# Hybrid attention block with two gated branches, output projection and residual norm

A Trainium2 kernel in Tile, and a series of changes to it. Each change is traced through the code, then its result is given.

The kernel normalizes and transposes `x` into a high and a low part, `uh` and `ul`, and multiplies them by weight chunks that `stream_gen` loads, splits and projects one after another. A loop of `NU + 2` steps runs 24 attention units in a pipeline: `qk_part` and `norm_part` for unit `s`, `t_part` for unit `s - 1` and `pv_part` for unit `s - 2`. `fill` places pieces of the weight stream between these parts, and `drain_to` forces a chunk to be finished. Matmuls write eight PSUM banks under the tags `mm`, `s`, `t` and `o`, while most intermediate results share the 14 slots of the tag `s4`. Semaphores and slot releases are derived from the tile accesses, so a tile that takes over a slot waits for every access to the tile that held it.

## The inputs

The reference program's inputs, by name, type and shape:

~~~text
x: float32 [1, 512, 1024]
norm_pre: float32 [1, 1024]
w_in: float32 [1, 1024, 5912]
cmp_pe_k: float32 [1, 32, 64]
cmp_w1_k: float32 [1, 32, 64, 128]
cmp_w2_k: float32 [1, 128, 64]
cmp_pe_v: float32 [1, 32, 64]
cmp_w1_v: float32 [1, 32, 64, 128]
cmp_w2_v: float32 [1, 128, 64]
w_branch_a: float32 [1, 512, 1024]
w_branch_b: float32 [1, 512, 1024]
w_o: float32 [1, 1024, 1024]
norm_post: float32 [1, 1024]
~~~

## The kernel

This version passes the check below.

~~~python
from contextlib import ExitStack
import numpy as np
import concourse.bass as bass
import concourse.tile as tile
from concourse import mybir
from concourse.masks import make_identity
from concourse._compat import with_exitstack
F32 = mybir.dt.float32
F32R = mybir.dt.float32r
AF = mybir.ActivationFunctionType
ALU = mybir.AluOpType
PSUM = bass.MemoryType.PSUM
T = 512
D = 1024
HD = 64
KT = D // 128
NT = T // 128
G, P = 2, 4
NB = 31
BIG = 1.0e30
EPS = 1e-6
C_QA, C_KC, C_KS, C_VS, C_KW, C_VW = 0, 512, 768, 896, 1024, 1152
C_ZA, C_QB, C_KB, C_VB, C_ZB, C_MG = 1304, 1816, 2328, 2840, 3352, 3864
SLOPES = [float(s) for s in (2.0 ** (-8.0 * np.arange(1, 17) / 16)).astype(np.float32)]
SL_A, SL_B = SLOPES[0::2], SLOPES[1::2]
PO = [0, 128, 384, 768]
TO = {0: 0, 2: 512, 3: 768, 1: 1024}
TQ0 = {0: 0, 1: 1, 2: 2, 3: 2}
@with_exitstack
def hybrid_block(ctx, tc, x, norm_pre, w_in, pe_k, w1_k, w2_k, pe_v, w1_v, w2_v,
                 w_a, w_b, w_o, norm_post, out):
    nc = tc.nc
    x, out = x[0], out[0]
    norm_pre, norm_post = norm_pre[0], norm_post[0]
    w_in, w_a, w_b, w_o = w_in[0], w_a[0], w_b[0], w_o[0]
    pe = {"k": pe_k[0], "v": pe_v[0]}
    w1 = {"k": w1_k[0], "v": w1_v[0]}
    w2 = {"k": w2_k[0], "v": w2_v[0]}
    act, dve, pool, pe_eng = nc.scalar, nc.vector, nc.gpsimd, nc.tensor
    def enter(**kw):
        return ctx.enter_context(tc.tile_pool(**kw))
    const = enter(name="const", bufs=1)
    wraw = enter(name="wraw", bufs=2)
    wspl = enter(name="wspl", bufs=3)
    psum = enter(name="psum", bufs=2, space=PSUM)
    s4 = enter(name="s4", bufs=14)
    zp = enter(name="zp", bufs=4)
    small = enter(name="small", bufs=2)
    def ps(tag, name):
        return psum.tile([128, 512], F32, tag=tag, name=name)
    def s4tile(name):
        return s4.tile([128, 1024], F32R, tag="s4", name=name)
    mm = pe_eng.matmul
    def f(ap):
        return ap.bitcast(F32)
    def bc_row(v):
        return bass.AP(tensor=v.tensor, offset=v.offset, ap=[[0, 128], [1, D]])
    uh = const.tile([128, KT, T], F32R, name="uh")
    ul = const.tile([128, KT, T], F32R, name="ul")
    ident = const.tile([128, 128], F32, name="ident")
    make_identity(nc, ident)
    neghalf = const.tile([128, 1], F32, name="neghalf")
    pool.memset(neghalf, -0.5)
    def cols(c0, n):
        return w_in[:, c0:c0 + n].rearrange("(k p) c -> p k c", p=128)
    class Chunk:
        def __init__(self, name, load, pieces, gen):
            self.name, self.load, self.pieces, self.gen = name, load, pieces, gen
            self.raw, self.slots = None, {}
        def do_load(self):
            if self.raw is None:
                self.raw = wraw.tile([128, 2048], F32, tag="raw", name="raw_" + self.name)
                self.load(self.raw)
        def split_pieces(self, s):
            def get():
                if s not in self.slots:
                    self.slots[s] = wspl.tile([128, 4096 // 2], F32R, tag="ws", name=f"ws_{self.name}_{s}")
                return self.slots[s]
            res = []
            for fn in self.pieces(s):
                def go(fn=fn):
                    src, hi, lo = fn(self.raw, get())
                    act.activation(hi, src, AF.Copy)
                    dve.tensor_tensor(lo, src, f(hi), op=ALU.subtract)
                res.append(go)
            return res
    def std_pieces(s):
        def piece(k0):
            def fn(raw, slot):
                r = raw.rearrange("p (k c) -> p k c", k=8)[:, k0:k0 + 2, s * 128:(s + 1) * 128]
                v = slot.rearrange("p (h k c) -> p h k c", h=2, k=8)
                return r, v[:, 0, k0:k0 + 2], v[:, 1, k0:k0 + 2]
            return fn
        return [piece(k) for k in range(0, 8, 2)]
    def half_pieces(n):
        kk = 1024 // n
        def pieces(s):
            def piece(k):
                def fn(raw, slot):
                    r = raw.rearrange("p (k c) -> p k c", c=n)[:, s * kk + k]
                    v = slot.rearrange("p (h k c) -> p h k c", h=2, c=n)
                    return r, v[:, 0, k], v[:, 1, k]
                return fn
            return [piece(k) for k in range(kk)]
        return pieces
    def pair_pieces(s):
        def piece(k0):
            def fn(raw, slot):
                r = raw.rearrange("p (k g c) -> p k g c", k=8, g=2)[:, k0:k0 + 2, :, s * 64:(s + 1) * 64]
                v = slot.rearrange("p (h k g c) -> p h k g c", h=2, k=8, g=2)
                return r, v[:, 0, k0:k0 + 2], v[:, 1, k0:k0 + 2]
            return fn
        return [piece(k) for k in range(0, 8, 2)]
    def w1_pieces(s):
        def piece(k0):
            def fn(raw, slot):
                r = raw.rearrange("p (l e) -> p l e", l=16)[:, 8 * s + k0:8 * s + k0 + 2]
                v = slot.rearrange("p (l h e) -> p l h e", l=8, h=2)
                return r, v[:, k0:k0 + 2, 0], v[:, k0:k0 + 2, 1]
            return fn
        return [piece(k) for k in range(0, 8, 2)]
    def proj(slot, dst, kts=range(KT), rh=None, rl=None):
        rh, rl = rh or (lambda k: uh[:, k]), rl or (lambda k: ul[:, k])
        v = slot.rearrange("p (h k c) -> p h k c", h=2, k=8)
        kts = list(kts)
        for n, k in enumerate(kts):
            mm(dst, v[:, 0, k], rh(n), start=(n == 0), stop=False)
            mm(dst, v[:, 0, k], rl(n), start=False, stop=False)
            mm(dst, v[:, 1, k], rh(n), start=False, stop=(n == len(kts) - 1))
            yield 0.65
    def std_gen(name, evac):
        def gen(ch):
            for s in range(2):
                pt = ps("mm", f"mm_{name}_{s}")
                yield from proj(ch.slots[s], pt)
                evac(s, pt)
                yield "slot"
        return gen
    def load_std(c0):
        def load(raw):
            nc.sync.dma_start(raw.rearrange("p (k c) -> p k c", k=8), cols(c0, 256))
        return load
    def load_two(c0, c1):
        def load(raw):
            r = raw.rearrange("p (k g c) -> p k g c", k=8, g=2)
            nc.sync.dma_start(r[:, :, 0], cols(c0, 128))
            nc.sync.dma_start(r[:, :, 1], cols(c1, 128))
        return load
    qs, kst, klo, vst, zs, zpair = {}, {}, {}, {}, {}, {}
    def evac_q(name):
        def evac(pt):
            t = s4tile("q_" + name)
            qs[name] = t
            v = t.rearrange("p (s q) -> p s q", s=2)
            act.activation(v[0:64, 0], pt[0:64], AF.Copy, scale=-0.125)
            act.activation(v[64:128, 1], pt[64:128], AF.Copy, scale=-0.125)
            dve.scalar_tensor_tensor(v[64:128, 0], pt[0:64], -0.125, f(v[0:64, 0]),
                                     op0=ALU.mult, op1=ALU.subtract)
            dve.scalar_tensor_tensor(v[0:64, 1], pt[64:128], -0.125, f(v[64:128, 1]),
                                     op0=ALU.mult, op1=ALU.subtract)
        return evac
    def evac_k(name):
        def evac(pt):
            t = s4tile("k_" + name)
            l = small.tile([128, T], F32R, tag="klo", bufs=4, name="klo_" + name)
            kst[name], klo[name] = t, l
            v = t.rearrange("p (s q) -> p s q", s=2)
            act.activation(v[0:64, 0], pt[0:64], AF.Copy)
            act.activation(v[64:128, 1], pt[64:128], AF.Copy)
            dve.tensor_tensor(l[0:64], pt[0:64], f(v[0:64, 0]), op=ALU.subtract)
            dve.tensor_tensor(l[64:128], pt[64:128], f(v[64:128, 1]), op=ALU.subtract)
            dve.tensor_copy(v[64:128, 0], v[0:64, 0])
            dve.tensor_copy(v[0:64, 1], v[64:128, 1])
        return evac
    def evac_z(idx):
        def evac(pt):
            sg = small.tile([128, T], F32, tag="ev", name=f"sg_{idx}")
            act.activation(sg, pt, AF.Tanh, scale=0.5)
            if idx % 2 == 0:
                zpair[0] = zp.tile([128, 1024], F32, tag="z", name=f"z_{idx}")
            z = zpair[0][:, (idx % 2) * 512:(idx % 2) * 512 + 512]
            zs[idx] = z
            dve.scalar_tensor_tensor(z, sg, 1.0, pt, op0=ALU.add, op1=ALU.mult)
        return evac
    def run(g):
        for _ in g:
            pass
    k2T = {}
    def evac_c(kv):
        def evac(pt):
            t = early.tile([128, 2, 256], F32, name="k2T_" + kv)
            k2T[kv] = t
            v = pt.rearrange("p (t r) -> p t r", r=2)
            act.activation(t[0:64, 0], v[0:64, :, 0], AF.Copy)
            dve.tensor_copy(t[64:128, 0], v[0:64, :, 1])
            act.activation(t[0:64, 1], v[64:128, :, 0], AF.Copy)
            dve.tensor_copy(t[64:128, 1], v[64:128, :, 1])
        return evac
    def w1_gen(kv):
        def gen(ch):
            bh, bl = blk[kv]
            pt = ps("mm", "mm_w1_" + kv)
            for s in range(2):
                v = ch.slots[s].rearrange("p (l e) -> p l e", l=8)
                for l in range(8):
                    lp = 8 * s + l
                    mm(pt[:62, 0:256], bh[:, lp], v[:, l], start=(lp == 0), stop=False)
                    mm(pt[:62, 0:256], bl[:, lp], v[:, l], start=False, stop=(lp == 15))
                    yield 0.22
                yield "slot"
            compress_tail(kv, pt)
        return gen
    def load_w1(kv):
        def load(raw):
            nc.sync.dma_start(raw.rearrange("p (l e) -> p l e", l=16),
                              w1[kv].rearrange("(l r) d e -> (r d) l e", r=2))
        return load
    def vb_gen(c):
        def gen(ch):
            banks = [ps("mm", f"mm_vb{c}_{b}") for b in range(2)]
            for s in range(2):
                v = ch.slots[s].rearrange("p (h k c) -> p h k c", h=2, k=4)
                for tt in range(NT):
                    o = banks[tt // 2][:, (tt % 2) * 256:(tt % 2) * 256 + 256]
                    a = slice(tt * 128, tt * 128 + 128)
                    for k in range(4):
                        kk = 4 * s + k
                        first = s == 0 and k == 0 and tt % 2 == 0
                        last = s == 1 and k == 3 and tt % 2 == 1
                        mm(o, uh[:, kk, a], v[:, 0, k], start=first, stop=False, skip_group_check=True)
                        mm(o, uh[:, kk, a], v[:, 1, k], start=False, stop=False, skip_group_check=True)
                        mm(o, ul[:, kk, a], v[:, 0, k], start=False, stop=last, skip_group_check=True)
                        if k % 2 == 1:
                            yield 0.65
                    if s == 1 and tt % 2 == 1:
                        b = tt // 2
                        src = banks[b].rearrange("p (t h d) -> p t h d", t=2, h=4)
                        for hp in range(2):
                            key = f"b{2 * c + hp}"
                            if b == 0:
                                vst[key] = s4tile("v_" + key)
                            dst = vst[key].rearrange("p (t h w d) -> p t h w d", t=4, h=2, w=2)
                            for t2 in range(2):
                                hi = dst[:, 2 * b + t2, :, 0]
                                act.activation(hi, src[:, t2, 2 * hp:2 * hp + 2], AF.Copy)
                                dve.tensor_tensor(dst[:, 2 * b + t2, :, 1], src[:, t2, 2 * hp:2 * hp + 2],
                                                  f(hi), op=ALU.subtract)
                yield "slot"
        return gen
    def load_pair(c0, c):
        def load(raw):
            r = raw.rearrange("p (k g c) -> p k g c", k=8, g=2)
            for g in range(G):
                nc.sync.dma_start(r[:, :, g], cols(c0 + g * 256 + c * 128, 128))
        return load
    def two_evacs(a, b):
        return lambda s, pt: (a, b)[s](pt)
    mst, mparts, ysp, gtile = {}, {}, {}, {}
    def load_ab(c):
        def load(raw):
            r = raw.rearrange("p (k c) -> p k c", k=8)
            wa = w_a[:, c * 256:c * 256 + 256].rearrange("(g k d) c -> g d k c", g=2, k=4)
            for g in range(2):
                nc.sync.dma_start(r[g * 64:(g + 1) * 64, 0:4], wa[g])
            nc.sync.dma_start(r[:, 4:8], w_b[:, c * 256:c * 256 + 256].rearrange("(k p) c -> p k c", p=128))
        return load
    def gate_evac(which, c):
        def evac(s, pt):
            if s == 0:
                gtile[which] = s4.tile([128, 1024], F32, tag="s4", name=f"g{which}_{c}")
            g = gtile[which][:, s * 512:(s + 1) * 512]
            act.activation(g, pt, AF.Tanh, scale=0.5)
            mparts[which, 2 * c + s] = g
        return evac
    def ab_gen(c):
        def gen(ch):
            for s in range(2):
                m = 2 * c + s
                pa = ps("s", f"pa_{m}")
                yield from proj(ch.slots[s], pa, range(0, 4),
                                lambda n: ysp["a", n][:, 0:512], lambda n: ysp["a", n][:, 512:1024])
                pb = ps("t", f"pb_{m}")
                yield from proj(ch.slots[s], pb, range(4, 8),
                                lambda n: ysp["b", n][:, 0:512], lambda n: ysp["b", n][:, 512:1024])
                ga, gb = mparts["a", m], mparts["b", m]
                dve.scalar_tensor_tensor(ga, ga, 1.0, pa, op0=ALU.add, op1=ALU.mult)
                dve.scalar_tensor_tensor(gb, gb, 1.0, pb, op0=ALU.add, op1=ALU.mult)
                pool.tensor_tensor(ga, ga, gb, op=ALU.add)
                if m < 4:
                    t = zp.tile([128, 1024], F32R, tag="z", name=f"m_{m}")
                else:
                    t = (s4 if m < 6 else mp).tile([128, 1024], F32R, tag="s4" if m < 6 else f"m{m}", name=f"m_{m}")
                t = t.rearrange("p (h q) -> p h q", h=2)
                mst[m] = t
                act.activation(t[:, 0], ga, AF.Copy)
                dve.tensor_tensor(t[:, 1], ga, f(t[:, 0]), op=ALU.subtract)
                yield "slot"
        return gen
    def load_wo(n, h):
        def load(raw):
            nc.sync.dma_start(raw.rearrange("p (k c) -> p k c", k=4),
                              w_o[h * 512:(h + 1) * 512, n * 512:(n + 1) * 512]
                              .rearrange("(k p) c -> p k c", p=128))
        return load
    def sel(ch, a, b):
        return Chunk(ch, a, std_pieces, b)
    early_chunks = [
        sel("kcvc", load_std(C_KC), std_gen("kcvc", two_evacs(evac_c("k"), evac_c("v")))),
        sel("ksw", load_two(C_KS, C_KW), std_gen("ksw", two_evacs(evac_k("ks"), evac_k("kw")))),
    ]
    for kv in "kv":
        early_chunks.append(Chunk("w1" + kv, load_w1(kv), w1_pieces, w1_gen(kv)))
    for c in range(2):
        early_chunks.append(Chunk(f"qa{c}", load_pair(C_QA, c), pair_pieces,
                                  std_gen(f"qa{c}", two_evacs(evac_q(f"a{2 * c}"), evac_q(f"a{2 * c + 1}")))))
    za = [Chunk(f"za{c}", load_pair(C_ZA, c), pair_pieces,
                std_gen(f"za{c}", two_evacs(evac_z(2 * c), evac_z(2 * c + 1)))) for c in range(2)]
    zb = [sel(f"zb{c}", load_std(C_ZB + 256 * c),
              std_gen(f"zb{c}", two_evacs(evac_z(4 + 2 * c), evac_z(5 + 2 * c)))) for c in range(2)]
    vb = [Chunk(f"vb{c}", load_std(C_VB + 256 * c), half_pieces(256), vb_gen(c)) for c in range(2)]
    qkb = [sel(f"qkb{t}", load_two(C_QB + 128 * t, C_KB + 128 * t),
               std_gen(f"qkb{t}", two_evacs(evac_q(f"b{t}"), evac_k(f"b{t}")))) for t in range(4)]
    fill_chunks = [za[0], za[1], vb[0], vb[1], zb[0], qkb[0], zb[1], qkb[1], qkb[2], qkb[3]]
    ga = [sel(f"ga{c}", load_std(C_MG + 256 * c), std_gen(f"ga{c}", gate_evac("a", c))) for c in range(4)]
    gb = [sel(f"gb{c}", load_std(C_MG + D + 256 * c), std_gen(f"gb{c}", gate_evac("b", c))) for c in range(4)]
    ab = [sel(f"ab{c}", load_ab(c), ab_gen(c)) for c in range(4)]
    merge_chunks = [ga[0], gb[0], ga[1], gb[1], ab[0], ga[2], gb[2], ab[1], ga[3], gb[3], ab[2], ab[3]]
    wo0_banks = []
    wo1 = {}
    def wo0_gen(h):
        def gen(ch):
            for s in range(2):
                v = ch.slots[s].rearrange("p (h k c) -> p h k c", h=2, k=2)
                for k in range(2):
                    kk = 4 * h + 2 * s + k
                    for tt in range(NT):
                        if kk == 0:
                            wo0_banks.append(ps("st"[tt // 2], f"wo0_{tt}"))
                        a = slice(tt * 128, tt * 128 + 128)
                        o = wo0_banks[tt]
                        mm(o, mst[kk][:, 0, a], v[:, 0, k], start=(kk == 0), stop=False)
                        mm(o, mst[kk][:, 0, a], v[:, 1, k], start=False, stop=False)
                        mm(o, mst[kk][:, 1, a], v[:, 0, k], start=False, stop=(kk == KT - 1))
                        yield 0.65
                yield "slot"
        return gen
    def wo1_gen(h):
        def gen(ch):
            wo1[h] = (ch.slots[0], ch.slots[1])
            yield 0.0
        return gen
    end_chunks = [Chunk(f"wo0{h}", load_wo(0, h), half_pieces(512), wo0_gen(h)) for h in range(2)]
    stream = early_chunks + fill_chunks + merge_chunks + end_chunks
    pos = {c.name: i for i, c in enumerate(stream)}
    state = {"done": -1, "spent": 0.0}
    def stream_gen():
        for i, ch in enumerate(stream):
            for j in (i, i + 1, i + 2):
                if j < len(stream) and (j <= i + 1 or True):
                    if j == i + 2:
                        continue
                    stream[j].do_load()
            nxt = stream[i + 1] if i + 1 < len(stream) else None
            todo = nxt.split_pieces(0) if nxt else []
            s = 0
            for y in ch.gen(ch):
                if y == "slot":
                    for go in todo:
                        go()
                    todo = []
                    if s == 0 and nxt:
                        todo = nxt.split_pieces(1)
                    s += 1
                else:
                    yield y
                    if todo:
                        todo.pop(0)()
            if i + 2 < len(stream):
                stream[i + 2].do_load()
            state["done"] = i
            yield 0.0
    sg = stream_gen()
    def fill(us):
        while us > 0 and (state["done"] < pos["gb1"] or state.get("open")):
            try:
                c = next(sg)
                us -= c
                state["spent"] += c
            except StopIteration:
                return
    def drain_to(name):
        while state["done"] < pos[name]:
            try:
                state["spent"] += next(sg)
            except StopIteration:
                return
    early_cm = tc.tile_pool(name="early", bufs=1)
    early = early_cm.__enter__()
    def rstd_of(ss, r, eps):
        dve.tensor_scalar(r, ss, 1.0 / D, eps, op0=ALU.mult, op1=ALU.add)
        pool.tensor_tensor(r, r, neghalf, op=ALU.pow)
    warm = const.tile([128, 1], F32, name="warm")
    act.activation(warm, neghalf, AF.Exp)
    xt = [early.tile([128, D], F32, name=f"x_{tt}") for tt in range(NT)]
    npre = s4.tile([128, D], F32, tag="s4", name="npre")
    ra = early.tile([128, KT, 280], F32, name="ra")
    wa_hl = early.tile([128, 2, KT, 280], F32R, name="wa_hl")
    gates = const.tile([128, NT, 24], F32, name="gates")
    def load_x(tt, parts=1):
        w = D // parts
        for c in range(0, D, w):
            nc.sync.dma_start(xt[tt][:, c:c + w], x[tt * 128:(tt + 1) * 128, c:c + w])
    def load_ra(h):
        k = slice(4 * h, 4 * h + 4)
        nc.sync.dma_start(ra[:, k, 0:128], cols(C_VS, 128)[:, k])
        nc.sync.dma_start(ra[:, k, 128:280], cols(C_VW, 152)[:, k])
    load_x(0, 2)
    nc.sync.dma_start(npre, bc_row(norm_pre))
    load_x(1)
    load_ra(0)
    load_ra(1)
    load_x(2)
    load_x(3)
    stream[0].do_load()
    cvt = {}
    for kv in "kv":
        t = s4.tile([128, 1024], F32, tag="s4", name="cv_" + kv)
        cvt[kv] = t
        nc.sync.dma_start(t[0:16, 0:128], pe[kv].rearrange("(l r) d -> l (r d)", r=2))
        for i in range(2 if kv == "k" else 1):
            nc.sync.dma_start(t[:, 128 + 64 * i:192 + 64 * i], w2[kv])
    rs, up, sss = {}, {}, {}
    def x_stats(tt, parts=1):
        sq = s4.tile([128, D], F32, tag="s4", name=f"sq_{tt}")
        ss = early.tile([128, 2], F32, name=f"ss_{tt}")
        rs[tt] = early.tile([128, 1], F32, name=f"rs_{tt}")
        w = D // parts
        for n in range(parts):
            act.activation(sq[:, n * w:n * w + w], xt[tt][:, n * w:n * w + w], AF.Square, accum_out=ss[:, n:n + 1])
        sss[tt] = ss
        if parts == 2:
            dve.tensor_tensor(ss[:, 0:1], ss[:, 0:1], ss[:, 1:2], op=ALU.add)
            x_stats_r(tt)
    def x_stats_act(tt):
        x_stats(tt)
    def x_stats_r(tt):
        rstd_of(sss[tt][:, 0:1], rs[tt], EPS)
    def x_scale(tt, h):
        c = slice(512 * h, 512 * h + 512)
        dve.scalar_tensor_tensor(xt[tt][:, c], xt[tt][:, c], rs[tt], npre[:, c], op0=ALU.mult, op1=ALU.mult)
    def x_transpose(tt, h):
        pt = ps("to"[h], f"ut_{tt}_{h}")
        for k in range(4):
            kk = 4 * h + k
            pe_eng.transpose(pt[:, k * 128:(k + 1) * 128], xt[tt][:, kk * 128:(kk + 1) * 128], ident)
        hi = uh[:, 4 * h:4 * h + 4, tt * 128:tt * 128 + 128]
        up[tt, h] = (pt.rearrange("p (k t) -> p k t", k=4), hi)
        act.activation(hi, up[tt, h][0], AF.Copy)
    def x_low(tt, h):
        pv, hi = up[tt, h]
        dve.tensor_tensor(ul[:, 4 * h:4 * h + 4, tt * 128:tt * 128 + 128], pv, f(hi), op=ALU.subtract)
    def wa_hi(k):
        act.activation(wa_hl[:, 0, k:k + 2], ra[:, k:k + 2], AF.Copy)
    def wa_lo(k):
        dve.tensor_tensor(wa_hl[:, 1, k:k + 2], ra[:, k:k + 2], f(wa_hl[:, 0, k:k + 2]), op=ALU.subtract)
    vst["slc"], vst["win"] = s4tile("v_slc"), s4tile("v_win")
    apt = {}
    def a_mm(tt, parts):
        a = slice(tt * 128, tt * 128 + 128)
        if tt not in apt:
            apt[tt] = ps("s", f"pa_{tt}")
        pt = apt[tt]
        for n in parts:
            u, h = ((uh, 0), (ul, 0), (uh, 1))[n]
            for k in range(KT):
                mm(pt[:, 0:280], u[:, k, a], wa_hl[:, h, k], start=(n == 0 and k == 0), stop=(n == 2 and k == KT - 1))
    def a_views(tt):
        for n, key in enumerate(("slc", "win")):
            dst = vst[key].rearrange("p (t h w d) -> p t h w d", t=4, h=2, w=2)
            yield apt[tt][:, n * 128:(n + 1) * 128].rearrange("p (h d) -> p h d", h=2), dst[:, tt, :, 0], dst[:, tt, :, 1]
    def a_evac_act(tt):
        for src, hi, lo in a_views(tt):
            act.activation(hi, src, AF.Copy)
        act.activation(gates[:, tt], apt[tt][:, 256:280], AF.Tanh, scale=0.5)
        pool.tensor_scalar(gates[:, tt], gates[:, tt], 0.5, 0.5, op0=ALU.mult, op1=ALU.add)
    def a_evac_dve(tt):
        for src, hi, lo in a_views(tt):
            dve.tensor_tensor(lo, src, f(hi), op=ALU.subtract)
    first = [p for sl in range(2) for p in stream[0].split_pieces(sl)]
    both = (0, 1)
    wt = ps("mm", "warmup")
    def keep_warm(n):
        for _ in range(n):
            mm(wt[:, 0:128], ident, ident, start=True, stop=True)
    with tc.manual_schedule():
        keep_warm(13)
        x_stats(0, 2)
        for h in both:
            x_scale(0, h)
        for h in both:
            x_transpose(0, h)
        keep_warm(8)
        wa_hi(0)
        x_stats_act(1)
        for h in both:
            x_low(0, h)
        wa_lo(0)
        x_stats_r(1)
        wa_hi(2)
        wa_hi(4)
        wa_hi(6)
        for h in both:
            x_scale(1, h)
        a_mm(0, (0, 1))
        wa_lo(2)
        wa_lo(4)
        wa_lo(6)
        for h in both:
            x_transpose(1, h)
        x_stats_act(2)
        a_mm(0, (2,))
        for h in both:
            x_low(1, h)
        x_stats_r(2)
        x_stats_act(3)
        for h in both:
            x_scale(2, h)
        x_stats_r(3)
        a_mm(1, (0, 1, 2))
        for h in both:
            x_transpose(2, h)
        a_evac_act(0)
        a_evac_dve(0)
        for h in both:
            x_low(2, h)
        for h in both:
            x_scale(3, h)
        a_mm(2, (0, 1))
        for h in both:
            x_transpose(3, h)
        for h in both:
            x_low(3, h)
        a_mm(2, (2,))
        a_evac_act(1)
        a_evac_dve(1)
        a_mm(3, (0, 1, 2))
        for p in first[:4]:
            p()
        a_evac_act(2)
        a_evac_dve(2)
        for p in first[4:]:
            p()
        a_evac_act(3)
        a_evac_dve(3)
    early_cm.__exit__(None, None, None)
    early_cm = tc.tile_pool(name="early2", bufs=1)
    early = early_cm.__enter__()
    kcsl = s4tile("kcsl")
    kcs = kcsl[:, 0:448].rearrange("p (g c) -> p g c", g=2)
    kcl = kcsl[:, 448:896].rearrange("p (g c) -> p g c", g=2)
    pool.memset(f(kcs), 0.0)
    pool.memset(f(kcl), 0.0)
    vcs = const.tile([128, 2, 128], F32R, name="vcs")
    blk, pe2, w2t = {}, {}, {}
    for kv in "kv":
        t = cvt[kv]
        w2t[kv] = t[:, 128:256].rearrange("p (a b) -> p a b", a=2)
        pt = ps("t", "ps_pe_" + kv)
        pe_eng.transpose(pt[:, 0:16], t[0:16, 0:128], ident[0:16, 0:16])
        pe2[kv] = t[:, 256:272]
        dve.tensor_copy(pe2[kv], pt[:, 0:16])
    def build_blocks(kv):
        b = early.tile([128, 16, 62], F32, tag="blk", bufs=2, name="blk_" + kv)
        bh = early.tile([128, 16, 62], F32R, name="blkh_" + kv)
        bl = early.tile([128, 16, 62], F32R, name="blkl_" + kv)
        src = k2T[kv].rearrange("p g (n l) -> p l g n", l=8)
        for h in range(2):
            o = b[:, 8 * h:8 * h + 8].rearrange("p l (g n) -> p l g n", g=2)
            dve.tensor_tensor(o, src[:, :, :, h:h + NB],
                              pe2[kv][:, 8 * h:8 * h + 8, None, None].to_broadcast([128, 8, 2, NB]), op=ALU.add)
        act.activation(bh, b, AF.Copy)
        dve.tensor_tensor(bl, b, f(bh), op=ALU.subtract)
        blk[kv] = (bh, bl)
    def compress_tail(kv, pt):
        h0 = early.tile([62, 128], F32, name="h0_" + kv)
        h1 = early.tile([62, 128], F32, name="h1_" + kv)
        act.activation(h0, pt[:62, 0:128], AF.Copy)
        dve.tensor_tensor(h0, pt[:62, 128:256], h0, op=ALU.add)
        act.activation(h1, h0, AF.Tanh, scale=0.5)
        dve.scalar_tensor_tensor(h0, h1, 1.0, h0, op0=ALU.add, op1=ALU.mult)
        ph = ps("t", "ph_" + kv)
        pe_eng.transpose(ph[:, 0:62], h0, ident[0:62, 0:62])
        if kv == "k":
            hT = early.tile([128, 62], F32, name="hT")
            dve.tensor_scalar(hT, ph[:, 0:62], 0.5, None, op0=ALU.mult)
            pk = ps("t", "pk")
            mm(pk[:, 0:62], w2t["k"].rearrange("p a b -> p (a b)"), hT, start=True, stop=True)
            src = pk[:, 0:62].rearrange("p (g n) -> p g n", g=2)
            act.activation(kcs[:, :, 96:96 + NB], src, AF.Copy)
            dve.tensor_tensor(kcl[:, :, 96:96 + NB], src, f(kcs[:, :, 96:96 + NB]), op=ALU.subtract)
        else:
            hr = early.tile([128, 2, 4, 32], F32, name="hr")
            pool.memset(hr, 0.0)
            src = ph[:, 0:62].rearrange("p (g n) -> p g n", g=2)
            for r4 in range(4):
                dve.tensor_scalar(hr[:, :, r4, 0:NB], src, 0.5, None, op0=ALU.mult)
            pv = ps("t", "pv")
            for g in range(G):
                mm(pv[:, g * 64:(g + 1) * 64], hr[:, g].rearrange("p a b -> p (a b)"), w2t["v"][:, 0],
                   start=True, stop=True)
            src = pv[:, 0:128].rearrange("p (g d) -> p g d", g=2)
            act.activation(vcs[:, :, 0:64], src, AF.Copy)
            dve.tensor_tensor(vcs[:, :, 64:128], src, f(vcs[:, :, 0:64]), op=ALU.subtract)
    drain_to("kcvc")
    build_blocks("k")
    build_blocks("v")
    drain_to("qa1")
    early_cm.__exit__(None, None, None)
    att_cm = tc.tile_pool(name="att", bufs=1)
    att = att_cm.__enter__()
    dbase = att.tile([128, T], F32, name="dbase")
    pool.iota(dbase, pattern=[[-1, T]], base=384, channel_multiplier=1, allow_small_or_imprecise_dtypes=True)
    pool.affine_select(out=dbase, in_=dbase, pattern=[[-1, T]], compare_op=ALU.is_ge, fill=BIG,
                       base=384, channel_multiplier=1)
    distc = att.tile([128, NT, 32], F32, name="distc")
    pool.iota(distc, pattern=[[128, NT], [-16, 32]], base=-31, channel_multiplier=1,
              allow_small_or_imprecise_dtypes=True)
    pool.affine_select(out=distc, in_=distc, pattern=[[128, NT], [-16, 32]], compare_op=ALU.is_ge, fill=BIG,
                       base=-31, channel_multiplier=1)
    pool.memset(distc[:, :, NB:32], BIG)
    pth = [att.tile([128, 1408], F32R, name=f"pth{i}") for i in range(2)]
    ptl = [att.tile([128, 1408], F32R, name=f"ptl{i}") for i in range(2)]
    for t in pth + ptl:
        pool.memset(f(t[:, TO[3]:TO[3] + 128]), 0.0)
    pch, pcl, csc = {}, {}, {}
    def cmp_scores(g):
        sp = ps("s", f"sc_{g}")
        r = slice(64 * g, 64 * g + 64)
        for p in range(P):
            q = qs[f"a{p}"][:, g * 512:g * 512 + 512]
            w = slice(96 - 32 * p, 224 - 32 * p)
            mm(sp, kcs[:, g, w], q, start=(p == 0), stop=False)
            mm(sp, kcl[r, g, w], q[r], start=False, stop=(p == P - 1))
        both = s4.tile([128, 1024], F32, tag="s4", name=f"sc_{g}")
        bias, sc = both[:, 0:512], both[:, 512:1024]
        b = bias.rearrange("p (i h n) -> p i h n", i=4, h=4)
        for p in range(P):
            pool.tensor_scalar(b[:, :, p], distc, SL_A[4 * g + p], None, op0=ALU.mult)
        s3 = sc.rearrange("p (a n) -> p a n", n=32)
        act.activation(sc, sp, AF.Copy)
        tp = ps("t", f"scT_{g}")
        for i in range(NT):
            pe_eng.transpose(tp[:, i * 128:(i + 1) * 128], sc[:, i * 128:(i + 1) * 128], ident)
        dve.tensor_tensor(sc, tp, bias, op=ALU.add)
        st = small.tile([128, 2, 16], F32, tag="cst", name=f"cst_{g}")
        dve.tensor_reduce(st[:, 0], s3, axis=mybir.AxisListType.X, op=ALU.min)
        dve.tensor_scalar(st[:, 0], st[:, 0], 1e20, None, op0=ALU.min)
        dve.tensor_tensor(s3, s3, st[:, 0, :, None].to_broadcast([128, 16, 32]), op=ALU.subtract)
        act.activation(sc, sc, AF.Exp, scale=-1.0)
        dve.tensor_reduce(st[:, 1], s3, axis=mybir.AxisListType.X, op=ALU.add)
        dve.tensor_scalar(st[:, 1], st[:, 1], 1e-30, None, op0=ALU.max)
        dve.reciprocal(st[:, 1], st[:, 1])
        dve.tensor_tensor(st[:, 1].rearrange("p (i h) -> p i h", i=4), st[:, 1].rearrange("p (i h) -> p i h", i=4),
                          gates[:, :, 4 * g:4 * g + 4], op=ALU.mult)
        dve.tensor_tensor(s3, s3, st[:, 1, :, None].to_broadcast([128, 16, 32]), op=ALU.mult)
        csc[g] = sc
    def cmp_transpose(g):
        sc = csc[g]
        tp = ps("t", f"tc_{g}")
        for i in range(NT):
            pe_eng.transpose(tp[:, i * 128:(i + 1) * 128], sc[:, i * 128:(i + 1) * 128], ident)
        h = att.tile([128, T], F32R, name=f"pch_{g}")
        l = att.tile([128, T], F32R, name=f"pcl_{g}")
        act.activation(h, tp, AF.Copy)
        dve.tensor_tensor(l, tp, f(h), op=ALU.subtract)
        pch[g], pcl[g] = h, l
    biases = {}
    def bias_of(key, slope):
        if key not in biases:
            t = att.tile([128, T], F32, tag="bias", bufs=2, name=f"bias_{key}")
            pool.tensor_scalar(t, dbase, slope, None, op0=ALU.mult)
            biases.clear()
            biases[key] = t
        return biases[key]
    pstate = {}
    def qk_part(u, i):
        un = units[u]
        if i == NT - 1:
            pt_ = att.tile([128, 1280], F32, tag="p", bufs=2, name=f"p_{u}")
            st = small.tile([128, 2, 4], F32, tag="st", bufs=3, name=f"st_{u}")
            pstate[u] = (pt_, st, bias_of(un["bias"], un["slope"]))
        pt_, st, bias = pstate[u]
        n = 128 * (i + 1)
        nn = max(n, 256)
        h = un["half"]
        r = slice(64 * h, 64 * h + 64)
        sp = ps("s", f"s_{u}_{i}")
        q = qs[un["q"]][:, h * 512 + i * 128:h * 512 + i * 128 + 128]
        mm(sp[:, 0:nn], q, kst[un["k"]][:, h * 512:h * 512 + nn], start=True, stop=False)
        mm(sp[:, 0:nn], q[r], klo[un["k"]][r, 0:nn], start=False, stop=True)
        pp = pt_[:, PO[i]:PO[i] + n]
        dve.tensor_tensor_reduce(pp, sp[:, 0:n], bias[:, 384 - 128 * i:512], 1.0, 3.0e38, ALU.add, ALU.min,
                                 st[:, 0, i:i + 1])
        act.activation(pp, pp, AF.Exp, bias=st[:, 0, i:i + 1], scale=-1.0, accum_out=st[:, 1, i:i + 1])
    def norm_part(u):
        un = units[u]
        pt_, st, _ = pstate[u]
        r = st[:, 1]
        dve.tensor_scalar(r, r, 1e-30, None, op0=ALU.max)
        dve.reciprocal(r, r)
        if un["gate"] is not None:
            dve.tensor_tensor(r, r, gates[:, :, un["gate"]], op=ALU.mult)
        for i in range(NT - 1, -1, -1):
            pp = pt_[:, PO[i]:PO[i] + 128 * (i + 1)]
            (dve if i >= 2 else pool).tensor_scalar(pp, pp, st[:, 1, i:i + 1], None, op0=ALU.mult)
    def t_part(u, bank):
        pt_ = pstate[u][0]
        h, l = pth[u % 2], ptl[u % 2]
        tp = ps("t", f"t_{u}_{bank}")
        if bank == 0:
            blocks, c0 = [(0, i) for i in range(4)], TO[0]
        elif bank == 1:
            blocks, c0 = [(3, 3), (1, 1), (1, 2), (1, 3)], TO[3] + 128
        else:
            blocks, c0 = [(2, 2), (2, 3)], TO[2]
        n = 128 * len(blocks)
        for b, (j, i) in enumerate(blocks):
            pe_eng.transpose(tp[:, b * 128:(b + 1) * 128], pt_[:, PO[i] + 128 * j:PO[i] + 128 * j + 128], ident)
        act.activation(h[:, c0:c0 + n], tp[:, 0:n], AF.Copy)
        dve.tensor_tensor(l[:, c0:c0 + n], tp[:, 0:n], f(h[:, c0:c0 + n]), op=ALU.subtract)
    ostate = {}
    def pv_part(u):
        un = units[u]
        first, last = un["first"], un["last"]
        if first:
            ostate["o"] = ps("o", f"o_{u}")
            if un["cmp"] is not None:
                g, p = un["cmp"]
                r = slice(32 * p, 32 * p + 32)
                mm(ostate["o"], vcs[r, g], pch[g][r], start=True, stop=False, tile_position=(32 * p, 0))
                mm(ostate["o"], vcs[r, g], pcl[g][r], start=False, stop=False, tile_position=(32 * p, 0))
                first = False
        o = ostate["o"]
        h, l = pth[u % 2], ptl[u % 2]
        vn, vh = un["v"]
        v = vst[vn].rearrange("p (t h w) -> p t h w", t=4, h=2)
        for j in range(NT):
            q0 = TQ0[j]
            n = 512 - 128 * q0
            mm(o[:, q0 * 128:512], v[:, j, vh], h[:, TO[j]:TO[j] + n], start=(first and j == 0), stop=False)
            mm(o[:, q0 * 128:512], v[:, j, vh], l[:, TO[j]:TO[j] + n], start=False, stop=(last and j == 3))
        if last:
            zt, half = un["z"]
            mine, other = slice(64 * half, 64 * half + 64), slice(64 - 64 * half, 128 - 64 * half)
            t = small.tile([128, T], F32, tag="ev", name=f"ot_{u}")
            act.activation(t[mine], o[other], AF.Copy, scale=0.5)
            dve.scalar_tensor_tensor(t[mine], o[mine], 0.5, t[mine], op0=ALU.mult, op1=ALU.add)
            pool.tensor_tensor(zs[zt][mine], t[mine], zs[zt][mine], op=ALU.mult)
            if half == 1 and zt >= 4:
                split_y(zt - 4)
                split_y(zt)
    def split_y(zt):
        br, n = ("a", zt) if zt < 4 else ("b", zt - 4)
        y = s4tile(f"ys_{br}{n}")
        ysp[br, n] = y
        act.activation(y[:, 0:512], zs[zt], AF.Copy)
        dve.tensor_tensor(y[:, 512:1024], zs[zt], f(y[:, 0:512]), op=ALU.subtract)
    units = []
    for p in range(P):
        for g in range(G):
            for b, kk in ((1, "s"), (2, "w")):
                units.append(dict(q=f"a{p}", half=g, k="k" + kk, v=({"s": "slc", "w": "win"}[kk], g),
                                  slope=SL_A[4 * g + p], bias=f"a{g}{p}", gate=8 * b + 4 * g + p,
                                  cmp=(g, p), first=b == 1, last=b == 2, z=(p, g)))
    NA = len(units)
    for hb in range(8):
        t, h = divmod(hb, 2)
        units.append(dict(q=f"b{t}", half=h, k=f"b{t}", v=(f"b{t}", h), slope=SL_B[hb], bias=f"b{hb}",
                          gate=None, cmp=None, first=True, last=True, z=(4 + t, h)))
    NU = len(units)
    state["spent"] = 0.0
    cmp_scores(0)
    def need(u):
        if u >= NA and (u - NA) % 2 == 0:
            drain_to(f"qkb{(u - NA) // 2}")
    total = sum(10.4 for c in stream[pos["za0"]:pos["gb1"] + 1])
    for s in range(NU + 2):
        f3 = max(0.0, total - state["spent"]) / (NU + 2 - s) / 3
        if s < NU:
            need(s)
            qk_part(s, 3)
            qk_part(s, 2)
        fill(f3)
        if s < NU:
            qk_part(s, 1)
            qk_part(s, 0)
            norm_part(s)
        if s == 0:
            cmp_scores(1)
        if s in (1, 2):
            cmp_transpose(s - 1)
        fill(f3)
        if 0 <= s - 2:
            pv_part(s - 2)
        if 0 <= s - 1 < NU:
            t_part(s - 1, 0)
            t_part(s - 1, 1)
        fill(f3)
        if 0 <= s - 1 < NU:
            t_part(s - 1, 2)
    att_cm.__exit__(None, None, None)
    mp = enter(name="mp", bufs=1)
    npost = mp.tile([128, D], F32, name="npost")
    nc.scalar.dma_start(npost, bc_row(norm_post))
    wo1h = mp.tile([128, 2, KT, 512], F32R, name="wo1h")
    run(sg)
    for h in range(2):
        raw = wraw.tile([128, 2048], F32, tag="raw", name=f"raw_wo1{h}")
        load_wo(1, h)(raw)
        r = raw.rearrange("p (k c) -> p k c", k=4)
        for k in range(4):
            act.activation(wo1h[:, 0, 4 * h + k], r[:, k], AF.Copy)
            dve.tensor_tensor(wo1h[:, 1, 4 * h + k], r[:, k], f(wo1h[:, 0, 4 * h + k]), op=ALU.subtract)
    for tt in range(NT):
        a = slice(tt * 128, tt * 128 + 128)
        two = wraw.tile([128, 2048], F32, tag="raw", name=f"xr_{tt}")
        xr = two[:, 0:D]
        nc.sync.dma_start(xr, x[a])
        ss = small.tile([128, 4], F32, tag="ss", name=f"sso_{tt}")
        r = ss[:, 3:4]
        scaled = []
        for n in range(2):
            if n == 0:
                o = wo0_banks[tt]
            else:
                o = ps(("mm", "o")[tt % 2], f"wo1_{tt}")
                for k in range(KT):
                    mm(o, mst[k][:, 0, a], wo1h[:, 0, k], start=(k == 0), stop=False)
                    mm(o, mst[k][:, 0, a], wo1h[:, 1, k], start=False, stop=False)
                    mm(o, mst[k][:, 1, a], wo1h[:, 0, k], start=False, stop=(k == KT - 1))
            sq = small.tile([128, T], F32, tag="ev", name=f"sqo_{tt}_{n}")
            act.activation(sq, o, AF.Square, accum_out=ss[:, n:n + 1])
            t = two[:, D + n * 512:D + n * 512 + 512]
            dve.tensor_tensor(t, o, npost[:, n * 512:n * 512 + 512], op=ALU.mult)
            scaled.append(t)
            if n == 0:
                dve.tensor_scalar(ss[:, 2:3], ss[:, 0:1], 1.0 / D, 4.0 * EPS, op0=ALU.mult, op1=ALU.add)
        dve.scalar_tensor_tensor(r, ss[:, 1:2], 1.0 / D, ss[:, 2:3], op0=ALU.mult, op1=ALU.add)
        pool.tensor_tensor(r, r, neghalf, op=ALU.pow)
        for n in range(2):
            c = slice(n * 512, n * 512 + 512)
            dve.scalar_tensor_tensor(xr[:, c], scaled[n], r, xr[:, c], op0=ALU.mult, op1=ALU.add)
            nc.sync.dma_start(out[a, c], xr[:, c])
_INS = ['x', 'norm_pre', 'w_in', 'cmp_pe_k', 'cmp_w1_k', 'cmp_w2_k', 'cmp_pe_v', 'cmp_w1_v', 'cmp_w2_v',
        'w_branch_a', 'w_branch_b', 'w_o', 'norm_post']
_OUTS = [((1, 512, 1024), 'float32')]
def kernel(**inputs):
    import numpy as _np
    import concourse.bacc as _bacc
    import concourse.tile as _tile
    from concourse import mybir as _mybir
    from concourse.bass_utils import run_bass_kernel_spmd as _run
    nc = _bacc.Bacc("TRN2", target_bir_lowering=False, num_devices=1)
    arrays, args = {}, []
    for name in _INS:
        a = _np.ascontiguousarray(inputs[name])
        arrays[f"in_{name}_dram"] = a
        args.append(nc.dram_tensor(f"in_{name}_dram", a.shape, _mybir.dt.from_np(a.dtype), kind="ExternalInput").ap())
    for i, (shape, dtype) in enumerate(_OUTS):
        dt = _mybir.dt.from_np(_np.dtype(dtype))
        args.append(nc.dram_tensor(f"out_{i}_dram", shape, dt, kind="ExternalOutput").ap())
    with _tile.TileContext(nc) as tc:
        hybrid_block(tc, *args)
    r = _run(nc, [arrays], core_ids=[0])
    got = tuple(r.results[0][f"out_{i}_dram"] for i in range(len(_OUTS)))
    return got[0]
~~~

## The check

Each version is built for the chip and then run in the instruction-level simulator with its race detector on. The run must end, and the outputs must be finite and agree with the reference within bounds. A version can fail by a data race (a PSUM bank conflict among them), a semaphore race, a deadlock, NaN or inf, wrong values, a read of memory that it has not written, or a refusal by the build. The simulator fills memory that was never written with NaN and refuses most reads of bytes that still belong to an earlier tile. Tile gives a tile its slot at its first write; tiles of one tag take their slots in the order in which the code first writes them, while other ready work may be reordered; a deadlock over slots is found when the kernel is built.

## Change 1, to the kernel above

~~~diff
--- before.py
+++ after.py
@@ -352,7 +352,7 @@
     end_chunks = [Chunk(f"wo0{h}", load_wo(0, h), half_pieces(512), wo0_gen(h)) for h in range(2)]
     stream = early_chunks + fill_chunks + merge_chunks + end_chunks
     pos = {c.name: i for i, c in enumerate(stream)}
-    state = {"done": -1, "spent": 0.0}
+    state = {"done": -1}
     def stream_gen():
         for i, ch in enumerate(stream):
             for j in (i, i + 1, i + 2):
@@ -383,15 +383,13 @@
     def fill(us):
         while us > 0 and (state["done"] < pos["gb1"] or state.get("open")):
             try:
-                c = next(sg)
-                us -= c
-                state["spent"] += c
+                us -= next(sg)
             except StopIteration:
                 return
     def drain_to(name):
         while state["done"] < pos[name]:
             try:
-                state["spent"] += next(sg)
+                next(sg)
             except StopIteration:
                 return
     early_cm = tc.tile_pool(name="early", bufs=1)
@@ -402,7 +400,7 @@
     warm = const.tile([128, 1], F32, name="warm")
     act.activation(warm, neghalf, AF.Exp)
     xt = [early.tile([128, D], F32, name=f"x_{tt}") for tt in range(NT)]
-    npre = s4.tile([128, D], F32, tag="s4", name="npre")
+    npre = early.tile([128, D], F32, name="npre")
     ra = early.tile([128, KT, 280], F32, name="ra")
     wa_hl = early.tile([128, 2, KT, 280], F32R, name="wa_hl")
     gates = const.tile([128, NT, 24], F32, name="gates")
@@ -555,9 +553,8 @@
     early_cm.__exit__(None, None, None)
     early_cm = tc.tile_pool(name="early2", bufs=1)
     early = early_cm.__enter__()
-    kcsl = s4tile("kcsl")
-    kcs = kcsl[:, 0:448].rearrange("p (g c) -> p g c", g=2)
-    kcl = kcsl[:, 448:896].rearrange("p (g c) -> p g c", g=2)
+    kcs = const.tile([128, 2, 32], F32R, name="kcs")
+    kcl = const.tile([128, 2, 32], F32R, name="kcl")
     pool.memset(f(kcs), 0.0)
     pool.memset(f(kcl), 0.0)
     vcs = const.tile([128, 2, 128], F32R, name="vcs")
@@ -596,8 +593,8 @@
             pk = ps("t", "pk")
             mm(pk[:, 0:62], w2t["k"].rearrange("p a b -> p (a b)"), hT, start=True, stop=True)
             src = pk[:, 0:62].rearrange("p (g n) -> p g n", g=2)
-            act.activation(kcs[:, :, 96:96 + NB], src, AF.Copy)
-            dve.tensor_tensor(kcl[:, :, 96:96 + NB], src, f(kcs[:, :, 96:96 + NB]), op=ALU.subtract)
+            act.activation(kcs[:, :, 0:NB], src, AF.Copy)
+            dve.tensor_tensor(kcl[:, :, 0:NB], src, f(kcs[:, :, 0:NB]), op=ALU.subtract)
         else:
             hr = early.tile([128, 2, 4, 32], F32, name="hr")
             pool.memset(hr, 0.0)
@@ -636,22 +633,20 @@
     def cmp_scores(g):
         sp = ps("s", f"sc_{g}")
         r = slice(64 * g, 64 * g + 64)
-        for p in range(P):
-            q = qs[f"a{p}"][:, g * 512:g * 512 + 512]
-            w = slice(96 - 32 * p, 224 - 32 * p)
-            mm(sp, kcs[:, g, w], q, start=(p == 0), stop=False)
-            mm(sp, kcl[r, g, w], q[r], start=False, stop=(p == P - 1))
+        for i in range(NT):
+            for p in range(P):
+                q = qs[f"a{p}"][:, g * 512 + i * 128:g * 512 + i * 128 + 128]
+                o = sp[:, i * 128 + p * 32:i * 128 + p * 32 + 32]
+                mm(o, q, kcs[:, g], start=True, stop=False)
+                mm(o, q[r], kcl[r, g], start=False, stop=True)
+                fill(0.6 if p % 2 else 0.0)
         both = s4.tile([128, 1024], F32, tag="s4", name=f"sc_{g}")
         bias, sc = both[:, 0:512], both[:, 512:1024]
         b = bias.rearrange("p (i h n) -> p i h n", i=4, h=4)
         for p in range(P):
             pool.tensor_scalar(b[:, :, p], distc, SL_A[4 * g + p], None, op0=ALU.mult)
         s3 = sc.rearrange("p (a n) -> p a n", n=32)
-        act.activation(sc, sp, AF.Copy)
-        tp = ps("t", f"scT_{g}")
-        for i in range(NT):
-            pe_eng.transpose(tp[:, i * 128:(i + 1) * 128], sc[:, i * 128:(i + 1) * 128], ident)
-        dve.tensor_tensor(sc, tp, bias, op=ALU.add)
+        dve.tensor_tensor(sc, sp, bias, op=ALU.add)
         st = small.tile([128, 2, 16], F32, tag="cst", name=f"cst_{g}")
         dve.tensor_reduce(st[:, 0], s3, axis=mybir.AxisListType.X, op=ALU.min)
         dve.tensor_scalar(st[:, 0], st[:, 0], 1e20, None, op0=ALU.min)
@@ -778,14 +773,13 @@
         units.append(dict(q=f"b{t}", half=h, k=f"b{t}", v=(f"b{t}", h), slope=SL_B[hb], bias=f"b{hb}",
                           gate=None, cmp=None, first=True, last=True, z=(4 + t, h)))
     NU = len(units)
-    state["spent"] = 0.0
     cmp_scores(0)
     def need(u):
         if u >= NA and (u - NA) % 2 == 0:
             drain_to(f"qkb{(u - NA) // 2}")
-    total = sum(10.4 for c in stream[pos["za0"]:pos["gb1"] + 1])
+    per = [5.5 for s in range(NU + 2)]
     for s in range(NU + 2):
-        f3 = max(0.0, total - state["spent"]) / (NU + 2 - s) / 3
+        f3 = per[s] / 3
         if s < NU:
             need(s)
             qk_part(s, 3)
~~~

The change moves `npre` into `early`, stores `kcs` and `kcl` as compact 32-column constants, makes `cmp_scores` write query-major scores directly with `fill` between its matmuls, and paces the loop by a constant. Two things are to be checked: whether each `start=True` group in `sp` leaves the other groups' results intact, and whether every `s4` first write finds a slot whose release does not depend on that write.

`sp` is `[128, 512]` F32, one 2 KiB bank. The loops write 16 groups of 32 disjoint columns at `i * 128 + p * 32`. In each group `mm(o, q, kcs[:, g], start=True, stop=False)` is followed directly by the `kcl` matmul with `stop=True`; `fill` comes after the pair and writes `mm` banks. The Trainium skill (PSUM — Partial Sum Buffer) states that a first matmul clears written bits over its bank and quadrants, not data. A closed group gets no further matmul, so its sums remain, and each second matmul finds the bits its own first one set.

Up to `q_a3`, `s4` has exactly 14 first writes. `sc_0` and `sc_1` come next; the four `sq_` tiles have no reader, so slots are free. All 16 tiles are released by the setup, the compression and units 0–15, which read no b tile. Twelve b tiles with `ga_0` and `gb_0` then need 14. Five b tiles are released before the first two `ys_` tiles, and occupancy stays at 12 or less until `m_4` makes 13; `gb_2` has had its last read before the first write of `m_5`.

Verdict: it passes the check.

Result: the version passed the check.

## Change 2, on top of change 1

~~~diff
--- before.py
+++ after.py
@@ -400,7 +400,7 @@
     warm = const.tile([128, 1], F32, name="warm")
     act.activation(warm, neghalf, AF.Exp)
     xt = [early.tile([128, D], F32, name=f"x_{tt}") for tt in range(NT)]
-    npre = early.tile([128, D], F32, name="npre")
+    npre = s4.tile([128, D], F32, tag="s4", name="npre")
     ra = early.tile([128, KT, 280], F32, name="ra")
     wa_hl = early.tile([128, 2, KT, 280], F32R, name="wa_hl")
     gates = const.tile([128, NT, 24], F32, name="gates")
~~~

The change allocates `npre` from the shared `s4` slots instead of giving it a tile of its own in `early`. Two things are to be checked: whether the `s4` tiles live at once, `npre` included, leave a slot for each later first write, and whether the last read of `npre` in `x_scale` precedes any reuse of its slot.

`npre` becomes the first `s4` write. `cv_k`, `cv_v`, `sq_0` to `sq_3`, `v_slc` and `v_win` make nine of 14 slots by the end of the manually ordered part, so nothing there waits. `k_ks`, `k_kw` and four `q_a` tiles bring the count to 15, and `sc_0`, `sc_1` to 17. Seven of these need nothing later: `npre`, four `sq_` tiles without a reader, and `cv_k`, `cv_v`, last used in `compress_tail`. Ten stay live. Units 0–15, `cmp_scores` and `cmp_transpose` release those ten and read no b tile, so the twelve b tiles with `ga_0` and `gb_0` fit in 14.

`npre` is read only in `x_scale`, eight times, the last being `x_scale(3, 1)` inside `tc.manual_schedule()`. The first write that needs a used slot is the fifteenth, `q_a3`, traced under `drain_to("qa1")`. A release depends on all accesses to its tile, so a new owner of that slot follows those eight vector reads. No later line names `npre`, and the slot changes hands with its contents no longer needed.

Verdict: it passes the check.

Result: the version passed the check.

## Change 3, on top of change 1

~~~diff
--- before.py
+++ after.py
@@ -646,7 +646,11 @@
         for p in range(P):
             pool.tensor_scalar(b[:, :, p], distc, SL_A[4 * g + p], None, op0=ALU.mult)
         s3 = sc.rearrange("p (a n) -> p a n", n=32)
-        dve.tensor_tensor(sc, sp, bias, op=ALU.add)
+        act.activation(sc, sp, AF.Copy)
+        tp = ps("t", f"scT_{g}")
+        for i in range(NT):
+            pe_eng.transpose(tp[:, i * 128:(i + 1) * 128], sc[:, i * 128:(i + 1) * 128], ident)
+        dve.tensor_tensor(sc, tp, bias, op=ALU.add)
         st = small.tile([128, 2, 16], F32, tag="cst", name=f"cst_{g}")
         dve.tensor_reduce(st[:, 0], s3, axis=mybir.AxisListType.X, op=ALU.min)
         dve.tensor_scalar(st[:, 0], st[:, 0], 1e20, None, op0=ALU.min)
~~~

The change makes `cmp_scores` copy `sp` to `sc`, transpose each 128-column block through a `t` bank, and add `bias` to the transposed result. Two things are to be checked: whether `tp` holds queries on partitions and heads and blocks on columns, as `bias` and `s3` do, and whether the added `scT_` tile gets its `t` slot without waiting on later work.

In `mm(o, q, kcs[:, g], ...)` the stationary `q` has 128 query columns and the moving `kcs[:, g]` has 32 block columns. `o` therefore holds 128 queries on partitions and 32 blocks on columns, starting at `i * 128 + p * 32`. `sp` already has the layout `p (i h n)` in which `bias` is built from `distc`. The added `pe_eng.transpose` moves element (query, 32p+n) of each block to (32p+n, query), so `tp` has heads and blocks on partitions and queries on columns.

`dve.tensor_tensor(sc, tp, bias, op=ALU.add)` then pairs column c of partition 32p+n with the bias of query 32p+n, head c // 32, block c % 32. The `BIG` mask falls on unrelated scores, and the reductions over `s3` normalize across 32 consecutive queries instead of 32 blocks. `cmp_transpose` and `pv_part` carry these weights into branch a.

`scT_` is read once, by that add, whose other input is `bias`; its `t` slot waits on nothing later. The kernel runs to its end with finite but wrong compressed attention.

Verdict: it gives wrong values.

Result: the version gave wrong values.

~~~text
output 0 (1, 512, 1024): relative error 1.183e-01 (under 2e-2 is asked for); farthest at (0, 269, 697): 0.463198184967041 for -1.571115493774414
~~~

## Change 4, to the kernel above

~~~diff
--- before.py
+++ after.py
@@ -778,14 +778,13 @@
         units.append(dict(q=f"b{t}", half=h, k=f"b{t}", v=(f"b{t}", h), slope=SL_B[hb], bias=f"b{hb}",
                           gate=None, cmp=None, first=True, last=True, z=(4 + t, h)))
     NU = len(units)
-    state["spent"] = 0.0
     cmp_scores(0)
     def need(u):
         if u >= NA and (u - NA) % 2 == 0:
             drain_to(f"qkb{(u - NA) // 2}")
-    total = sum(10.4 for c in stream[pos["za0"]:pos["gb1"] + 1])
+    per = [5.5 for s in range(NU + 2)]
     for s in range(NU + 2):
-        f3 = max(0.0, total - state["spent"]) / (NU + 2 - s) / 3
+        f3 = per[s] / 3
         if s < NU:
             need(s)
             qk_part(s, 3)
~~~

The change replaces the adaptive share `f3`, computed from `total` and `state["spent"]`, with a constant 5.5 per step divided by three. Two things are to be checked: whether each `zs` and `vst` entry has been produced by the stream before `pv_part` uses it, and whether the `s4` first writes at the new pace avoid waiting on releases that come later in order.

`f3` is 5.5 / 3, about 1.83, so each `fill` takes three pieces of 0.65 and each step nine; a chunk has 16 pieces. `zs[0]` to `zs[3]` are written in steps 0 to 3, and `pv_part` first uses them in steps 3, 7, 11 and 15. `vb0` and `vb1` fill the four `vst` entries in steps 4 to 7, and `zs[4]` to `zs[7]` are complete by step 12. The first b unit, 16, reaches `pv_part` in step 18. Every entry precedes its use.

The loop opens with eight tiles for branch a, `kcsl` and `sc_0`; `sc_1` makes 11 of 14 slots, and `kcsl`, `sc_0`, `sc_1` are finished by step 2. The largest count in the loop is 13, first in step 14: `v_slc`, `v_win`, `k_ks`, `k_kw`, `q_a3`, four `v_b` and four tiles of `qkb0` and `qkb1`. `qk_part` of units 14 and 15 then releases `k_ks`, `k_kw` and `q_a3`. After that 12 is the maximum until `m_4` makes 13, and `gb_2` has had its last read before the first write of `m_5`, so no first write waits on a later one.

Verdict: it passes the check.

Result: the version passed the check.
